# A layer of modulated attention, linear recurrence and gated feed-forward with caches

A Trainium2 kernel in raw Bass, and a series of changes to it. Each change is traced through the code, then its result is given.

The kernel runs one layer over 512 prompt and 64 sample columns as a raw program for five engines. The sync engine streams weight blocks into four `raw` slots, the Activation engine copies each into `w_hi`, the vector engine puts the remainder in `w_lo`, and the tensor engine multiplies both parts into banks of `ps`. The phases are `ada` (8 turns), `qkv` (8 heads), `lru` (8 turns), `out` (4 turns) and the feed-forward part (48 tiles in 8 groups). Each of the first four phases runs its first turn or turns straight, with integer indices, and the rest in a hardware loop with a register index. Order between engines, and most order between dependent instructions of one engine, comes from counted semaphores such as `blk_used`, `hi_done`, `lo_done` and one per hand-over of a buffer.

## The inputs

The reference program's inputs, by name, type and shape:

~~~text
x_prompt: float32 [1, 512, 2048]
x_sample: float32 [8, 8, 2048]
c_prompt: float32 [1, 2048]
c_sample: float32 [8, 2048]
cache_k: float32 [1, 80, 128, 8, 128]
cache_v: float32 [1, 80, 128, 8, 128]
page_table: int32 [8, 8]
state_lru_conv: float32 [1, 8, 3, 1024]
state_lru_h: float32 [1, 8, 1024]
state_ffn_conv: float32 [1, 8, 2, 12288]
w_ada: float32 [1, 2048, 12288]
b_ada: float32 [1, 12288]
g_norm1: float32 [1, 2048]
w_in: float32 [1, 2048, 5120]
g_q: float32 [1, 128]
g_k: float32 [1, 128]
b_sb: float32 [1, 8]
w_lru_conv: float32 [1, 4, 1024]
b_lru_conv: float32 [1, 1024]
w_lru_a: float32 [1, 8, 128, 128]
b_lru_a: float32 [1, 8, 128]
w_lru_x: float32 [1, 8, 128, 128]
b_lru_x: float32 [1, 8, 128]
lru_lambda: float32 [1, 1024]
w_out: float32 [1, 2048, 2048]
g_norm2: float32 [1, 2048]
w_up: float32 [1, 2048, 12288]
w_ffn_conv: float32 [1, 3, 12288]
b_ffn_conv: float32 [1, 12288]
w_down: float32 [1, 6144, 2048]
~~~

## The kernel

This version passes the check below. Parts that the changes do not touch are left out, as marked.

~~~python
from contextlib import ExitStack
import concourse.bass as bass
from concourse import mybir
F32 = mybir.dt.float32
F32R = mybir.dt.float32r
I32 = mybir.dt.int32
ALU = mybir.AluOpType
ACT = mybir.ActivationFunctionType
P = 128
D = 2048
KT = D // P
SEQ = 512
NB = 8
NS = 8
SAMP = NB * NS
T = SEQ + SAMP
HALF = T // 2
NH = 8
NL = 8
PAGES = 8
KB = 8
SLOTS = 4
NFF = 48
G = 6
NG = NFF // G
NM = 96
CB = 10
EPS = 1e-6
SCALE = float(P) ** -0.5
LRU_C = 8.0
V_BADA, V_G1, V_G2 = 0, 96, 112
V_LCW, V_LCB, V_BA, V_BX, V_LAM, V_GQ, V_GK = 128, 160, 168, 176, 184, 192, 193
V_FCW, V_FCB = 256, 544
B_ADA, B_QKV, B_LRU, B_OUT, B_FFN = 0, 64, 160, 256, 304
J0 = (0, 512, 896, 1152)
QW = (512, 384, 256, 128)
ZB = ((5, 0), (6, 0), (7, 0), (7, 256))
def wait(eng, sem, value):
    if not isinstance(value, int) or value > 0:
        eng.wait_ge(sem, value)
def turns(eng, n, body, straight=1):
    for i in range(straight):
        body(i)
    with eng.Fori(straight, n) as i:
        body(i)
def starts(i):
    return isinstance(i, int) and i == 0
def turn(base, i, per):
    return base + per * i, base // SLOTS + (per // SLOTS) * i
def ffn_up(g, j):
    return B_FFN + 40 * g + 4 * j, B_FFN // SLOTS + 10 * g + j
def ffn_down(g, m):
    return B_FFN + 40 * g + 24 + 4 * m, B_FFN // SLOTS + 10 * g + 6 + m
class Chain:
    def __init__(self, eng, sem):
        self.eng, self.sem, self.start, self.base, self.n = eng, sem, 0, 0, 0
    def enter(self, offset, per):
        self.base, self.per, self.n = offset + self.start, per, 0
    def leave(self):
        assert self.n == self.per, f"{self.n} steps, not {self.per}"
    def advance(self, total):
        self.start += total
    def step(self, ins):
        ins.then_inc(self.sem, 1)
        self.n += 1
    def settle(self):
        self.eng.wait_ge(self.sem, self.base + self.n)
    def link(self, ins):
        self.step(ins)
        self.settle()
def build(nc, x_prompt, x_sample, c_prompt, c_sample, cache_k, cache_v, page_table,
# ... lines 72 to 80 left out
    def sb(name, shape, dt=F32):
        return ctx.enter_context(nc.sbuf_tensor(name, shape, dt))
    def tmp(name, shape, dt=F32):
        return temps.enter_context(nc.sbuf_tensor(name, shape, dt))
    names = {}
    def sem(name):
        if name not in names:
            names[name] = ctx.enter_context(nc.semaphore(name))
        return names[name]
    x_save = nc.dram_tensor("x_save", (P, KT * T), F32, kind="Internal").ap()
    with ctx:
        act_hi = sb("act_hi", [P, KT, T], F32R)
        act_lo = sb("act_lo", [P, KT, T], F32R)
        X = sb("X", [P, KT, T])
# ... lines 95 to 180 left out
        ps = ctx.enter_context(nc.psum_tensor("ps", [P, 8, 512], F32))
        gps = [ps[:, 0:2, 0:HALF], ps[:, 2:4, 0:HALF]]
        def flat2(a):
            return a.rearrange("p (h n) -> p h n", h=2)
# ... lines 185 to 195 left out
        def _(sp):
            def load(u, k, view, row, nk, col):
                wait(sp, lo_done, u[0] + (k - SLOTS + 1))
                sp.dma_start(raw[k % SLOTS][:, 0:nk, :],
                             view[:, bass.ds(row, nk), bass.ds(col, P)]).then_inc(s_raw[k % SLOTS], 16)
            def tile(u, k, view, col):
                for h in range(2):
                    load(u, k + h, view, h * KB, KB, col)
# ... lines 204 to 209 left out
            def rows(t, p0, n, src):
                sp.dma_start(vr[p0:p0 + n, t, :], src).then_inc(vecs, 16)
# ... lines 212 to 234 left out
            def ada(i):
                u = turn(B_ADA, i, 8)
                for j in range(4):
                    tile(u, 2 * j, wa_v, 512 * i + 128 * j)
            turns(sp, 8, ada)
            def qkv(i):
                u = turn(B_QKV, i, 12)
                for j in range(3):
                    tile(u, 4 * j, wi_v, 128 * i + 1024 * j)
                    tile(u, 4 * j + 2, wa_v, 384 * i + (32 + j) * 128)
# ... lines 245 to 270 left out
            for t in range(5):
                sp.wait_ge(sem("y_even"), 2 * t + 2)
                sp.wait_ge(sem("y_odd"), 2 * t + 2)
                dst = y_prompt[0, t * P:(t + 1) * P, :] if t < 4 else y_sample.rearrange("b t d -> (b t) d")
                sp.dma_start(dst, yr[0:P if t < 4 else SAMP, t % 2, :]).then_inc(sem(f"y_stored{t % 2}"), 16)
            sp.wait_ge(sem("y_stored0"), 48)
            sp.wait_ge(sem("y_stored1"), 32)
        @block.tensor
        def _(pe):
            def ready(u, k):
                pe.wait_ge(lo_done, u[0] + (k + 1))
            def product(u, k, out, hi, lo, nk=KB, first=True, last=True, k0=0, each=None):
                ready(u, k)
                s = k % SLOTS
                for kk in range(nk):
                    if each is not None:
                        pe.wait_ge(each, k0 + kk + 1)
                    for w, xs in ((w_hi, (hi, lo)), (w_lo, (hi,))):
                        for x in xs:
                            for h in range(2):
                                mm = pe.matmul(out[:, h, :], w[s][:, kk, :], x[:, k0 + kk, h * HALF:(h + 1) * HALF],
                                               start=first and kk == 0 and w is w_hi and x is hi,
                                               stop=last and kk == nk - 1 and w is w_lo)
                mm.then_inc(blk_used, 1)
                return mm
# ... lines 296 to 319 left out
            pe.wait_ge(sem("c_taken"), 1)
            pe.wait_ge(sem("vecs_taken"), 3)
            XB = ((5, 7), (6, 3))
            def squares(k, first, last, ready_sem):
                pe.wait_ge(ready_sem, k + 1)
                for h in range(2):
# ... lines 326 to 342 left out
            def ada(i):
                u = turn(B_ADA, i, 8)
                wait(pe, sem("bank4_taken"), i)
                for j in range(4):
                    ada_chunk(u, 2 * j, j)
            turns(pe, 8, ada)
            def scores(i):
                pe.wait_ge(sem("qk_ready"), i)
                pe.wait_ge(sem("rk_taken"), i)
                wait(pe, sem("o_taken"), i - 1)
                for j in range(4):
                    b, c = ZB[j]
                    pe.matmul(ps[:, b, c:c + QW[j]], kf[:, j * P:(j + 1) * P], qf[:, j * P:SEQ], start=True, stop=True)
                pe.matmul(ps[0:SAMP, 4, 384:384 + SAMP], kf[:, SEQ:T], qf[:, SEQ:T], start=True, stop=True) \
                  .then_inc(sem("scores_mm"), 1)
# ... lines 358 to 375 left out
            def weigh(i):
                pe.wait_ge(sem("w_ready"), i)
                pe.wait_ge(sem("vn_taken"), i)
                for j in range(4):
                    mm = pe.matmul(ps[:, 7, j * P:SEQ], vn[:, j, :], wt[:, J0[j]:J0[j] + QW[j]],
                                   start=j == 0, stop=j == 3)
                mm.then_inc(sem("o_mm"), 1)
            def head_squares(b0, src, out_sem):
                for h in range(2):
                    mm = pe.matmul(ps[:, b0 + h, 0:HALF], neg_ones[:], src[:, h * HALF:(h + 1) * HALF],
                                   start=True, stop=True)
                mm.then_inc(out_sem, 1)
            def qkv(i):
                u = turn(B_QKV, i, 12)
                first = starts(i)
                wait(pe, sem("v_out"), i)
                each = sem("x1_ready") if first else None
                product(u, 0, gps[0], act_hi, act_lo, last=False, each=each)
                product(u, 1, gps[0], act_hi, act_lo, first=False, k0=KB, each=each)
                pe.wait_ge(sem("bank4_taken"), i + 8)
                ada_chunk(u, 2, 0)
                if not first:
                    scores(i)
                wait(pe, sem("rq_taken"), i)
                product(u, 4, gps[1], act_hi, act_lo, last=False)
                product(u, 5, gps[1], act_hi, act_lo, first=False, k0=KB)
                ada_chunk(u, 6, 1)
                if not first:
                    sums(i)
                pe.wait_ge(sem("q_out"), 2 * i + 2)
                product(u, 8, gps[0], act_hi, act_lo, last=False)
                pe.wait_ge(sem("k_out"), 2 * i + 2)
                if not first:
                    turn_kv(i)
                product(u, 9, gps[0], act_hi, act_lo, first=False, k0=KB)
                ada_chunk(u, 10, 2)
                if not first:
                    weigh(i)
                    pe.wait_ge(sem("kn_taken"), i)
                head_squares(2, sqq, sem("ssq_mm"))
                head_squares(5, sqk, sem("ssk_mm"))
            turns(pe, NH, qkv, 2)
            pe.wait_ge(sem("bank4_taken"), 16)
            pe.wait_ge(sem("rq_taken"), NH)
            scores(NH)
            sums(NH)
            turn_kv(NH)
            weigh(NH)
            pe.wait_ge(sem("o_taken"), NH)
            pe.wait_ge(sem("self_sp_ready"), 1)
            pe.matmul(ps[0:SAMP, 7, :], neg_later[0:SAMP, 0:SAMP], zs[0:SAMP].rearrange("p h q -> p (h q)"),
                      start=True, stop=True).then_inc(sem("self_mm"), 1)
            pe.wait_ge(sem("self_done"), 1)
            def turn_k(i, s, a):
                if a == 0:
                    pe.wait_ge(sem(f"k_loaded{s % 2}"), 64 * i + 16 * (s // 2 + 1))
                wait(pe, sem(("ka_taken", "kb_taken")[a]), 8 * i + s)
                for h in range(4):
                    mm = pe.transpose(ps[:, 5 + a, h * P:(h + 1) * P], kpg[s % 2][:, 4 * a + h, :], ident[:])
# ... lines 435 to 450 left out
            def lru(i):
                u = turn(B_LRU, i, 12)
                wait(pe, sem("r_taken"), i)
                product(u, 0, gps[0], act_hi, act_lo, last=False)
                wait(pe, sem("o2_taken"), i)
                pages(i, 0)
                product(u, 1, gps[0], act_hi, act_lo, first=False, k0=KB)
                pe.wait_ge(sem("bank4_taken"), i + 17)
                ada_chunk(u, 2, 0)
                ada_chunk(u, 4, 1)
                pages(i, 4)
                wait(pe, sem("i_taken"), i)
                product(u, 6, gps[1], act_hi, act_lo, last=False)
                pe.wait_ge(sem("spc_ready"), i + 1)
# ... lines 465 to 491 left out
            turns(pe, NL, lru)
            def sum2(m, slot, first, last):
                pe.wait_ge(sem("sq2_ready"), m + 1)
                for h in range(2):
# ... lines 496 to 498 left out
            def out(i):
                u = turn(B_OUT, i, 12)
                first = isinstance(i, int)
                for j in range(4):
                    wait(pe, sem("x2_ready"), 4 * i + (j - 1))
                    if first and j == 0:
                        pe.wait_ge(sem("r_taken"), NL)
                    if first and j == 1:
                        pe.wait_ge(sem("i_taken"), NL)
                    k = (0, 2, 6, 8)[j]
                    each = sem("mix_ready") if first and j == 0 else None
                    product(u, k, gps[j % 2], act_hi, act_lo, last=False, each=each)
                    product(u, k + 1, gps[j % 2], act_hi, act_lo, first=False, k0=KB, each=each)
                    if j % 2:
                        if j == 1:
                            pe.wait_ge(sem("bank4_taken"), i + 25)
                        ada_chunk(u, k + 2, j // 2)
                    if not first or j:
                        sum2(4 * i + (j - 1), (j + 1) % 2, first and j == 1, False)
            turns(pe, 4, out)
            sum2(KT - 1, 1, False, True)
            pe.wait_ge(sem("ffn_state_loaded"), 16)
# ... lines 521 to 528 left out
            def up_tile(g, j, each=None):
                u, nt = ffn_up(g, j), G * g + j
                wait(pe, sem("gate_out"), 3 * nt)
                if not isinstance(g, int) or g:
                    pe.wait_ge(sem("y_taken"), KT * g)
                product(u, 0, gps[0], act_hi, act_lo, last=False, each=each)
                product(u, 1, gps[0], act_hi, act_lo, first=False, k0=KB, each=each)
                if each is not None:
                    pe.wait_ge(sem("cv_taken"), 3)
                    pe.wait_ge(sem("lnew_taken"), 2)
                wait(pe, sem("value_out"), 3 * nt)
                product(u, 2, gps[1], act_hi, act_lo, last=False)
                product(u, 3, gps[1], act_hi, act_lo, first=False, k0=KB)
            def down(g):
                pe.wait_ge(sem("gate_out"), 3 * G * g + 3 * G)
                pe.wait_ge(sem("value_out"), 3 * G * g + 3 * G)
                pe.wait_ge(sem("g_ready"), G * g + G)
                def four(m):
                    u = ffn_down(g, m)
                    for c in range(4):
                        if not isinstance(m, int) or m or c >= 2:
                            pe.wait_ge(sem("y_taken"), KT * g + 4 * m + c - 1)
                        product(u, c, gps[c % 2], g_hi, g_lo, nk=G)
                four(0)
                with pe.Fori(1, 4) as m:
                    four(m)
            up_tile(0, 0, each=sem("x3_ready"))
            with pe.Fori(1, G) as j:
                up_tile(0, j)
            down(0)
            with pe.Fori(1, NG) as g:
                with pe.Fori(0, G) as j:
                    up_tile(g, j)
                down(g)
            pe.wait_ge(sem("y_taken"), KT * NG)
            pe.wait_ge(sem("cv_saved"), 4 * NFF)
            n = 0
            for t in range(5):
                w = P if t < 4 else SAMP
                for q in range(4):
                    if n >= 8:
                        pe.wait_ge(sem("y_odd" if n % 2 else "y_even"), (n - 8) // 2 + 1)
                    for k in range(4):
                        mm = pe.transpose(ps[0:w, n % 8, k * P:(k + 1) * P], X[:, 4 * q + k, t * P:t * P + w], ident[:])
                    mm.then_inc(sem("y_turned"), 1)
                    n += 1
            cvf = cv[:].rearrange("p r m -> p (r m)")
            for q in range(4):
                pe.wait_ge(sem("y_odd" if n % 2 else "y_even"), (n - 8) // 2 + 1)
                for k in range(4):
                    t = 4 * q + k
# ... lines 580 to 585 left out
        def _(act):
            ch = Chain(act, sem("act_steps"))
            def hi(u, k):
                s = k % SLOTS
                wait(act, blk_used, u[0] + (k - SLOTS + 1))
                act.wait_ge(s_raw[s], 16 * u[1] + 16 * (k // SLOTS + 1))
                act.activation(w_hi[s][:], raw[s][:], ACT.Copy).then_inc(hi_done, 1)
            def used(u, k):
                act.wait_ge(blk_used, u[0] + k)
# ... lines 595 to 600 left out
            act.wait_ge(sem("vecs_turned"), 1)
            act.activation(vec[:, 0:512], ps[:, 1, :], ACT.Copy).then_inc(sem("vecs_taken"), 1)
            act.activation(vec[:, 512:640], ps[:, 2, 0:P], ACT.Copy).then_inc(sem("vecs_taken"), 1)
            u = turn(B_ADA, 0, 8)
            for k in range(SLOTS):
                hi(u, k)
            act.wait_ge(sem("c_taken"), 1)
            for k in range(KT):
# ... lines 609 to 614 left out
                act.activation(sq[:, k % 2, :], X[:, k, :], ACT.Square).then_inc(sem("sq_ready"), 1)
            act.dma_start(x_save, X[:].rearrange("p k n -> p (k n)")).then_inc(sem("x_saved"), 16)
            act.wait_ge(sem("squares_used"), KT)
            ch.enter(0, 1)
# ... lines 619 to 621 left out
            def ada(i):
                u = turn(B_ADA, i, 8)
                for k in range(8):
                    hi(u, k + SLOTS)
            turns(act, 8, ada)
            for k in range(KT):
                act.wait_ge(sem("hp_ready"), k + 1)
                act.activation(act_hi[:, k, 0:SEQ], hp[k % 2], ACT.Identity, bias=mod[:, k, 8:9]).then_inc(sem("x1_hi"), 1)
                if k == 0:
                    act.wait_ge(sem("hs_ready"), 1)
                    act.activation(act_hi[:, :, SEQ:T], mod_t.rearrange("p (k n) -> p k n", n=SAMP), ACT.Copy) \
                       .then_inc(sem("x1_hi_s"), 1)
            act.wait_ge(sem("vecs_taken"), 3)
            act.wait_ge(sem("x_saved"), 16)
            def softplus_part(i):
                act.wait_ge(sem("z_taken"), i)
                ch.link(act.activation(wt[:], zf[:], ACT.Abs))
                ch.link(act.activation(wt[:], wt[:], ACT.Exp, scale=-1.0))
                act.activation(wt[:], wt[:], ACT.Ln, bias=1.0).then_inc(sem("lz_ready"), 1)
            def weights(i):
                act.wait_ge(sem("arg_ready"), i)
                act.activation(wt[:], zf[:], ACT.Exp).then_inc(sem("w_exp"), 1)
            def take_v(i):
                act.wait_ge(sem("kv_turned"), i)
                wait(act, sem("o_mm"), i - 1)
                wait(act, sem("v_stored"), 16 * i - 16)
                act.activation(vn[:], ps[:, 2, :].rearrange("p (t d) -> p t d", d=P), ACT.Copy).then_inc(sem("vn_taken"), 1)
            def take_o(i):
                act.wait_ge(sem("o_mm"), i)
                act.activation(X[:, bass.ds(i - 1, 1), 0:SEQ].rearrange("p a n -> p (a n)"), ps[:, 7, :], ACT.Copy).then_inc(sem("o_taken"), 1)
            def qkv(i):
                u, prev = turn(B_QKV, i, 12), not starts(i)
                hi(u, 4)
                hi(u, 5)
                used(u, 2)
                wait(act, sem("qk_ready"), i)
                act.activation(flat2(sqq[:]), gps[0], ACT.Square).then_inc(sem("q_out"), 1)
                act.activation(flat2(qraw[:]), gps[0], ACT.Copy).then_inc(sem("q_out"), 1)
                hi(u, 6)
                hi(u, 7)
                if prev:
                    ch.enter(2 * i - 2, 2)
                    softplus_part(i)
                    ch.leave()
                hi(u, 8)
                hi(u, 9)
                used(u, 6)
                act.activation(flat2(sqk[:]), gps[1], ACT.Square).then_inc(sem("k_out"), 1)
                act.activation(flat2(kraw[:]), gps[1], ACT.Copy).then_inc(sem("k_out"), 1)
                hi(u, 10)
                hi(u, 11)
                if prev:
                    weights(i)
                hi(u, 12)
                if prev:
                    take_v(i)
                hi(u, 13)
                used(u, 10)
                act.activation(flat2(vf[:]), gps[0], ACT.Copy).then_inc(sem("v_out"), 1)
                hi(u, 14)
                hi(u, 15)
                if prev:
                    take_o(i)
                for src, b0, mm, rd, done in ((sqq, 2, "ssq_mm", "rq_taken", "rq_ready"),
                                              (sqk, 5, "ssk_mm", "rk_taken", "rk_ready")):
                    act.wait_ge(sem(mm), i + 1)
                    act.activation(flat2(src[:]), ps[:, b0:b0 + 2, 0:HALF], ACT.Ln, bias=eps[:], scale=-1.0 / P) \
                       .then_inc(sem(rd), 1)
                    act.wait_ge(sem(rd), i + 1)
                    act.activation(src[:], src[:], ACT.Exp, scale=-0.5).then_inc(sem(done), 1)
            turns(act, NH, qkv, 2)
            ch.advance(2 * NH - 2)
            ch.enter(0, 2)
            softplus_part(NH)
            ch.leave()
            ch.advance(2)
            weights(NH)
            take_v(NH)
            take_o(NH)
            zsf = zs[0:SAMP].rearrange("p h q -> p (h q)")
            ch.enter(0, 5)
            act.wait_ge(sem("self_z"), 1)
            ch.link(act.activation(wself[:], zsf, ACT.Abs))
            ch.link(act.activation(wself[:], wself[:], ACT.Exp, scale=-1.0))
            act.activation(wself[:], wself[:], ACT.Ln, bias=1.0).then_inc(sem("self_l"), 1)
            act.wait_ge(sem("self_arg"), 1)
            act.activation(wself[:], spc[0:SAMP, :], ACT.Exp).then_inc(sem("self_w"), 1)
            lam = vec[:, V_LAM:V_LAM + NL]
            ch.link(act.activation(c8[:, 0, :], lam, ACT.Abs))
            ch.link(act.activation(c8[:, 0, :], c8[:, 0, :], ACT.Exp, scale=-1.0))
            ch.link(act.activation(c8[:, 0, :], c8[:, 0, :], ACT.Ln, bias=1.0))
            ch.leave()
            ch.advance(5)
            act.activation(c8[:, 1, :], lam, ACT.Relu, scale=-1.0).then_inc(sem("c8_parts"), 1)
            def recurrence(i):
                act.wait_ge(sem("c8_ready"), 1)
                act.wait_ge(sem("r_taken"), i)
                act.wait_ge(sem("lnew_saved"), 2 * i)
                act.wait_ge(sem("xc_ready"), i)
                act.activation(Lc[:], La[:], ACT.Exp, scale=c8[:, 0, bass.ds(i - 1, 1)]).then_inc(sem("a_ready"), 1)
                act.activation(xlp[:, 3:3 + T], La[:], ACT.Tanh, scale=c8[:, 1, bass.ds(i - 1, 1)]).then_inc(sem("a_ready"), 1)
                act.wait_ge(sem("m2_ready"), i)
                act.activation(xlp[:, 3:3 + T], xlp[:, 3:3 + T], ACT.Sqrt).then_inc(sem("m_ready"), 1)
            def take_keys(i, s):
                act.wait_ge(sem("ka_turned"), 8 * i + (s + 1))
                wait(act, sem("ka_used"), 8 * i + s)
                act.activation(kt_[0][:], ps[:, 5, :].rearrange("p (h k) -> p h k", k=P), ACT.Copy).then_inc(sem("ka_taken"), 1)
            def lru(i):
                u = turn(B_LRU, i, 12)
                if not isinstance(i, int):
                    recurrence(i)
                    ch.enter(2 * i, 2)
                else:
                    ch.enter(0, 2)
                hi(u, 4)
# ... lines 737 to 739 left out
                used(u, 2)
                wait(act, sem("lru_done"), i)
                act.activation(xlp[:, 3:3 + HALF], ps[:, 0, 0:HALF], ACT.Copy).then_inc(sem("xl_out"), 1)
                act.activation(xlp[:, 3 + HALF:3 + SEQ], ps[:, 1, 0:SEQ - HALF], ACT.Copy).then_inc(sem("xl_out"), 1)
# ... lines 744 to 762 left out
                act.wait_ge(sem("r_mm"), i + 1)
                act.activation(flat2(La[:]), gps[0], ACT.Sigmoid, bias=vec[:, bass.ds(V_BA + i, 1)]).then_inc(sem("r_taken"), 1)
                act.wait_ge(sem("i_mm"), i + 1)
                act.activation(flat2(Lb[:]), gps[1], ACT.Sigmoid, bias=vec[:, bass.ds(V_BX + i, 1)]).then_inc(sem("i_taken"), 1)
                act.wait_ge(sem("o2_mm"), i + 1)
                act.activation(X[:, 0:NH, bass.ds(SEQ + NS * i, NS)], ps[:, 7, 0:NH * NS].rearrange("p (h q) -> p h q", q=NS),
                               ACT.Copy).then_inc(sem("o2_taken"), 1)
            turns(act, NL, lru)
            ch.advance(2 * NL)
            recurrence(NL)
            act.wait_ge(blk_used, B_OUT)
            act.wait_ge(sem("o_taken"), NH)
            act.wait_ge(sem("o2_taken"), NL)
            for k in range(KT):
                if k == KT - 1:
                    act.wait_ge(sem("lru_done"), NL)
                act.activation(act_hi[:, k, :], X[:, k, :], ACT.Copy).then_inc(sem("mix_hi"), 1)
            def out(i):
                u = turn(B_OUT, i, 12)
                for j in range(4):
                    k = (0, 2, 6, 8)[j]
                    hi(u, k + 4)
                    hi(u, k + 5)
                    if j % 2:
                        hi(u, k + 6)
                        hi(u, k + 7)
                    act.wait_ge(sem("x2_ready"), 4 * i + (j + 1))
                    wait(act, sem("sq2_used"), 4 * i + (j - 1))
                    act.activation(sq2[:, j % 2, :], X[:, bass.ds(4 * i + j, 1), :].rearrange("p a n -> p (a n)"), ACT.Square) \
                       .then_inc(sem("sq2_ready"), 1)
            turns(act, 4, out)
            act.wait_ge(sem("sq2_used"), KT)
            act.activation(flat2(rs2[:]), ps[:, 5:7, 0:HALF], ACT.Ln, bias=eps[:], scale=-1.0 / D).then_inc(sem("rs2_taken"), 1)
# ... lines 796 to 808 left out
            def take_up(u, which, nt, done):
                wait(act, sem("cv_saved"), 4 * nt)
                wait(act, sem("g_ready"), nt)
                b0 = 2 * which
                act.activation(up[which][:, 2:2 + HALF], ps[:, b0, 0:HALF], ACT.Copy).then_inc(done, 1)
# ... lines 814 to 816 left out
            def up_tile(g, j):
                u, nt = ffn_up(g, j), G * g + j
                hi(u, 4)
                hi(u, 5)
                used(u, 2)
                take_up(u, 0, nt, sem("gate_out"))
                hi(u, 6)
                hi(u, 7)
                used(u, 4)
                take_up(u, 1, nt, sem("value_out"))
                act.wait_ge(sem("gate_conv"), nt + 1)
                act.activation(uc[0][:], uc[0][:], ACT.Gelu_apprx_tanh).then_inc(sem("gelu_done"), 1)
                act.wait_ge(sem("gp_ready"), nt + 1)
                act.activation(g_hi[:, bass.ds(j, 1), :].rearrange("p a n -> p (a n)"), gp[:], ACT.Copy).then_inc(sem("g_hi_ready"), 1)
            def down(g, last):
                def four(m, end=False):
                    u = ffn_down(g, m)
                    if not end:
                        for c in range(4):
                            hi(u, c + 4)
                with act.Fori(0, 3) as m:
                    four(m)
                four(3, last)
# ... lines 840 to 864 left out
        def _(dve):
            ch = Chain(dve, sem("dve_steps"))
            def lo(u, k):
                s = k % SLOTS
                dve.wait_ge(hi_done, u[0] + (k + 1))
                dve.tensor_tensor(w_lo[s][:], raw[s][:], w_hi[s][:].bitcast(F32), ALU.subtract).then_inc(lo_done, 1)
# ... lines 871 to 884 left out
            dve.wait_ge(sem("vecs_turned"), 1)
            dve.tensor_copy(lst[:], ps[:, 3, 0:256]).then_inc(sem("vecs_taken"), 1)
            u = turn(B_ADA, 0, 8)
            for k in range(SLOTS):
                lo(u, k)
            for k in range(KT):
                dve.wait_ge(sem("x_turned"), k + 1)
                dve.tensor_copy(X[:, k, SEQ:T], ps[:, (7, 3)[k % 2], 0:SAMP]).then_inc(sem("x_taken_s"), 1)
            dve.wait_ge(sem("vecs_taken"), 3)
            dve.wait_ge(sem("bias_loaded"), 16)
            dve.wait_ge(sem("consts"), 1)
            def ada(i):
                u = turn(B_ADA, i, 8)
                for k in range(8):
                    lo(u, k + SLOTS)
                take_mod(u, 8, 4, 4 * i, i)
# ... lines 901 to 937 left out
            def softplus(i):
                dve.wait_ge(sem("scores_mm"), i)
                hb = bias_h[:, bass.ds(i - 1, 1)]
                for b, j0, n in ((5, 0, 512), (6, 512, 384), (7, 896, 384)):
                    ins = dve.tensor_scalar(zf[:, j0:j0 + n], ps[:, b, 0:n], SCALE, hb, ALU.mult, ALU.add)
                ins.then_inc(sem("z_taken"), 1)
                dve.wait_ge(sem("z_taken"), i)
                dve.wait_ge(sem("lz_ready"), i)
                dve.scalar_tensor_tensor(sp_[:], zf[:], 0.0, wt[:], ALU.max, ALU.add).then_inc(sem("sp_whole"), 1)
                dve.wait_ge(sem("sp_whole"), 2 * i - 1)
                dve.tensor_tensor(zf[:], zf[:], sp_[:], ALU.subtract).then_inc(sem("sp_whole"), 1)
                dve.wait_ge(sem("sp_whole"), 2 * i)
                for j in J0:
                    ins = dve.tensor_tensor(sp_[:, j:j + P], sp_[:, j:j + P], before[:], ALU.mult)
                ins.then_inc(sem("sp_ready"), 1)
            def log_weights(i):
                dve.wait_ge(sem("sums_mm"), i)
                dve.wait_ge(sem("sp_ready"), i)
                for b, j0, n in ((5, 0, 512), (6, 512, 384), (7, 896, 384)):
                    ins = dve.tensor_tensor(zf[:, j0:j0 + n], ps[:, b, 0:n], zf[:, j0:j0 + n], ALU.add)
                ins.then_inc(sem("arg_ready"), 1)
                dve.wait_ge(sem("w_exp"), i)
                for j in J0:
                    ins = dve.tensor_tensor(wt[:, j:j + P], wt[:, j:j + P], before[:], ALU.mult)
                ins.then_inc(sem("w_ready"), 1)
            def take_k(i):
                dve.wait_ge(sem("kv_turned"), i)
                if not isinstance(i, int) or i > 1:
                    dve.wait_ge(sem("k_stored"), 16 * i - 16)
                dve.tensor_copy(kn[:], ps[:, 3, :].rearrange("p (t d) -> p t d", d=P)).then_inc(sem("kn_taken"), 1)
            def take_sample(i):
                if not isinstance(i, int) or i > 1:
                    dve.wait_ge(sem("ks_stored"), 16 * i - 16)
                b4 = ps[0:SAMP, 4, :]
                h = bass.ds(i - 1, 1)
                dve.tensor_copy(vs[:, h, :].rearrange("p a d -> p (a d)"), b4[:, 128:256])
                dve.tensor_copy(ksn[:], b4[:, 256:384])
                dve.tensor_copy(zs[0:SAMP, h, :].rearrange("p a d -> p (a d)"), b4[:, 384:448]).then_inc(sem("bank4_taken"), 1)
            def qkv(i):
                u, prev = turn(B_QKV, i, 12), not starts(i)
                for k in range(4, 8):
                    lo(u, k)
                if prev:
                    softplus(i)
                for k in range(8, 12):
                    lo(u, k)
                if prev:
                    log_weights(i)
                lo(u, 12)
                if prev:
                    take_k(i)
                for k in range(13, 16):
                    lo(u, k)
                take_mod(u, 12, 3, 32 + 3 * i, 8 + i, done=not prev)
                if prev:
                    take_sample(i)
                dve.wait_ge(sem("rq_ready"), i + 1)
                dve.scalar_tensor_tensor(qf[:], qraw[:], vec[:, V_GQ:V_GQ + 1], sqq[:], ALU.mult, ALU.mult) \
                   .then_inc(sem("qf_ready"), 1)
                dve.wait_ge(sem("qf_ready"), i + 1)
                dve.tensor_copy(qs[:, bass.ds(i, 1), :].rearrange("p a n -> p (a n)"), qf[:, SEQ:T])
                dve.wait_ge(sem("rk_ready"), i + 1)
                dve.scalar_tensor_tensor(kf[:], kraw[:], vec[:, V_GK:V_GK + 1], sqk[:], ALU.mult, ALU.mult) \
                   .then_inc(sem("qk_ready"), 1)
            turns(dve, NH, qkv, 2)
            softplus(NH)
            log_weights(NH)
            take_k(NH)
            take_sample(NH)
            dve.wait_ge(sem("x_saved"), 16)
            dve.wait_ge(sem("zs_zeroed"), 1)
            dve.wait_ge(sem("o_taken"), NH)
            dve.wait_ge(sem("v_stored"), 16 * NH)
            dve.wait_ge(sem("k_stored"), 16 * NH)
            dve.wait_ge(sem("ks_stored"), 16 * NH)
            dve.wait_ge(sem("bank4_taken"), 17)
            z3, zf_ = zs[0:SAMP], zs[0:SAMP].rearrange("p h q -> p (h q)")
            same3 = same[:].unsqueeze(1).to_broadcast([SAMP, NH, SAMP])
            ch.enter(0, 5)
            dve.scalar_tensor_tensor(z3, z3, SCALE, bias_h[0:SAMP, :].unsqueeze(2).to_broadcast([SAMP, NH, SAMP]),
                                     ALU.mult, ALU.add).then_inc(sem("self_z"), 1)
            dve.wait_ge(sem("self_z"), 1)
            dve.wait_ge(sem("self_l"), 1)
# ... lines 1021 to 1042 left out
            def recurrence(i):
                n = i - 1
                xd = xlp[:, 3:3 + T]
                dve.wait_ge(sem("a_ready"), 2 * i)
                ch.link(dve.tensor_tensor(La[:], Lc[:], Lc[:], ALU.mult))
                dve.scalar_tensor_tensor(xd, La[:], 1.0, xd, ALU.add, ALU.mult).then_inc(sem("m2_ready"), 1)
                dve.wait_ge(sem("i_taken"), i)
                ch.link(dve.tensor_tensor(Lb[:], Lb[:], xc[:], ALU.mult))
                dve.wait_ge(sem("m_ready"), i)
                ch.link(dve.memset(xd[:, 0:1], 1.0))
                ch.link(dve.tensor_tensor(Lb[:], Lb[:], xd, ALU.mult))
                a_s = Lc[:, SEQ:T].rearrange("p (b t) -> p b t", t=NS)[:, :, 0:1]
                b_s = Lb[:, SEQ:T].rearrange("p (b t) -> p b t", t=NS)[:, :, 0:1]
                h0 = lst[:, 192:256].rearrange("p (b n) -> p b n", n=NL)[:, :, bass.ds(n, 1)]
                t8 = La[:, 0:NB].unsqueeze(2)
                ch.link(dve.tensor_tensor(t8, a_s, h0, ALU.mult))
                ch.link(dve.tensor_tensor(b_s, b_s, t8, ALU.add))
                ch.link(dve.memset(a_s, 0.0))
                ch.step(dve.tensor_tensor_scan(xc[:, 0:SEQ], Lc[:, 0:SEQ], Lb[:, 0:SEQ], 0.0, ALU.mult, ALU.add))
                ch.link(dve.tensor_tensor_scan(xc[:, SEQ:T], Lc[:, SEQ:T], Lb[:, SEQ:T], 0.0, ALU.mult, ALU.add))
                dve.tensor_copy(lnew[:, bass.ds(n + 216, 1)], xc[:, SEQ - 1:SEQ])
                dve.tensor_copy(lnew[:, 224:288].rearrange("p (b n) -> p b n", n=NL)[:, :, bass.ds(n, 1)],
                                xc[:, SEQ:T].rearrange("p (b t) -> p b t", t=NS)[:, :, NS - 1:NS])
                dve.tensor_tensor(X[:, bass.ds(n + NH, 1), :].rearrange("p a n -> p (a n)"), xc[:], gg[:], ALU.mult) \
                   .then_inc(sem("lru_done"), 1)
            def take_keys(i, s):
                dve.wait_ge(sem("kb_turned"), 8 * i + (s + 1))
                wait(dve, sem("kb_used"), 8 * i + s)
                dve.tensor_copy(kt_[1][:], ps[:, 6, :].rearrange("p (h k) -> p h k", k=P)).then_inc(sem("kb_taken"), 1)
            RS, LS = 9, 17
            def lru(i):
# ... lines 1074 to 1110 left out
                ch.step(dve.tensor_tensor(zc[:], zc[:], spc[:], ALU.subtract))
                wait(dve, sem("o2_mm"), i)
                ch.link(dve.tensor_copy(suf[:, 448:512].rearrange("p (h q) -> p h q", q=NS), zs[:, :, bass.ds(NS * i, NS)]))
                for s in range(6, -1, -1):
# ... lines 1115 to 1132 left out
            ch.advance(RS)
            dve.wait_ge(sem("lru_done"), NL)
            for k in range(KT):
                dve.wait_ge(sem("mix_hi"), k + 1)
# ... lines 1137 to 1203 left out
            def up_tile(g, j):
                u, nt = ffn_up(g, j), G * g + j
                ch.enter(12 * nt, 12)
                lo(u, 4)
                lo(u, 5)
                convolve(0, nt, sem("gate_out"), sem("gate_conv"))
                lo(u, 6)
                lo(u, 7)
                convolve(1, nt, sem("value_out"), sem("value_conv"))
                dve.wait_ge(sem("value_conv"), nt + 1)
                dve.wait_ge(sem("gelu_done"), nt + 1)
                dve.tensor_tensor(gp[:], uc[0][:], uc[1][:], ALU.mult).then_inc(sem("gp_ready"), 1)
                dve.wait_ge(sem("gp_ready"), nt + 1)
                dve.wait_ge(sem("g_hi_ready"), nt + 1)
                h = bass.ds(j, 1)
                dve.tensor_tensor(g_lo[:, h, :].rearrange("p a n -> p (a n)"), gp[:],
                                  g_hi[:, h, :].rearrange("p a n -> p (a n)").bitcast(F32), ALU.subtract).then_inc(sem("g_ready"), 1)
                ch.leave()
            def down(g, last):
                def four(m, end=False):
                    u = ffn_down(g, m)
                    for c in range(4):
                        if not end:
                            lo(u, c + 4)
                        mm = 4 * m + c
                        tiles = KT * g + mm
                        dve.wait_ge(blk_used, u[0] + (c + 1))
                        wait(dve, sem("y_taken"), tiles)
                        tile_ = X[:, bass.ds(mm, 1), :].rearrange("p a n -> p (a n)")
                        gt = mod[:, bass.ds(mm + 80, 1), :].rearrange("p a c -> p (a c)")
                        ts_ = tile_[:, SEQ:T].rearrange("p (b t) -> p b t", t=NS)
                        f, a = gated(mm, 2 * (c % 2), gt[:, 8:9], gt[:, 0:NB].unsqueeze(2), tile_, ts_,
                                     t64b[:, c % 2, :].rearrange("p (b t) -> p b t", t=NS), None)
                        dve.wait_ge(sem("gated_part"), tiles + (KT + 1))
                        f(*a).then_inc(sem("y_taken"), 1)
                four(0)
                with dve.Fori(1, 3) as m:
                    four(m)
                four(3, last)
# ... lines 1243 to 1269 left out
        def _(pool):
            def hold(name, value):
                wait(pool, sem(name), value)
                if not isinstance(value, int):
                    pool.sem_inc(sem("pool_waits"), 1)
# ... lines 1275 to 1297 left out
            pool.wait_ge(sem("x1_ready"), KT)
            pool.memset(zs[SAMP:P], 0.0).then_inc(sem("zs_zeroed"), 1)
            kpo = k_prompt[0, 0].rearrange("t p h d -> p t h d")
            vpo = v_prompt[0, 0].rearrange("t p h d -> p t h d")
            kso = k_sample[0].rearrange("b t h d -> (b t) h d")
            vso = v_sample[0].rearrange("b t h d -> (b t) h d")
            def store(i):
                h = bass.ds(i - 1, 1)
                hold("vn_taken", i)
                pool.dma_start(vpo[:, :, h, :].rearrange("p t h d -> p t (h d)"), vn[:]).then_inc(sem("v_stored"), 16)
                hold("kn_taken", i)
                pool.dma_start(kpo[:, :, h, :].rearrange("p t h d -> p t (h d)"), kn[:]).then_inc(sem("k_stored"), 16)
# ... lines 1310 to 1320 left out
            def page(i, s):
                return pool.value_load(pt[0:1, bass.ds(8 * i + s, 1)], min_val=0, max_val=npool - 1)
            def load(i, s, dst, src, name, free):
                v = page(i, s)
                hold(free, 8 * i + (s - 1))
                pool.dma_start(dst[s % 2][:].rearrange("p h d -> p (h d)"),
                               src[bass.ds(v, 1)].rearrange("n p c -> p (n c)")).then_inc(sem(f"{name}{s % 2}"), 16)
# ... lines 1328 to 1344 left out
            turns(pool, NL, lru)
            pool.wait_ge(sem("lru_done"), NL)
            pool.wait_ge(sem("o2_taken"), NL)
            pool.wait_ge(sem("vs_stored"), 16)
            pool.dma_start(str_[:], state_ffn_conv.rearrange("a b w (r c) -> (a b w r) c", c=P)
                           .rearrange("(j p) c -> p j c", p=P)).then_inc(sem("ffn_state_loaded"), 16)
            xs_v = x_save.rearrange("p (k n) -> p k n", n=T)
            pool.wait_ge(sem("x_saved"), 16)
            def residual(i):
                for j in range(4):
# ... lines 1355 to 1370 left out
            def save(which, nt, conv_sem, out_sem):
                pool.wait_ge(conv_sem, nt + 1)
                m = bass.ds(nt + NFF * which, 1)
                pool.tensor_copy(cv[:, 0:2, m], up[which][:, SEQ:SEQ + 2].unsqueeze(2)).then_inc(sem("cv_saved"), 1)
                pool.tensor_copy(cv[:, 2:18, m].rearrange("p (b w) c -> p b (w c)", w=2), up_s[which][:, :, 8:10]).then_inc(sem("cv_saved"), 1)
            def states(nt):
                save(0, nt, sem("gate_conv"), None)
                save(1, nt, sem("value_conv"), None)
# ... lines 1379 to 1389 left out
_INS = ['x_prompt', 'x_sample', 'c_prompt', 'c_sample', 'cache_k', 'cache_v', 'page_table',
# ... lines 1391 to 1394 left out
_OUTS = [(1, 512, 2048), (8, 8, 2048), (1, 1, 4, 128, 8, 128), (1, 1, 4, 128, 8, 128), (1, 8, 8, 8, 128),
         (1, 8, 8, 8, 128), (1, 1, 3, 1024), (1, 8, 3, 1024), (1, 1, 1024), (1, 8, 1024),
         (1, 1, 2, 12288), (1, 8, 2, 12288)]
def kernel(**inputs):
# ... lines 1399 to 1404 left out
    for name in _INS:
        a = _np.ascontiguousarray(inputs[name])
        arrays[f"in_{name}_dram"] = a
        args.append(nc.dram_tensor(f"in_{name}_dram", a.shape, _mybir.dt.from_np(a.dtype), kind="ExternalInput").ap())
    for i, shape in enumerate(_OUTS):
        args.append(nc.dram_tensor(f"out_{i}_dram", shape, F32, kind="ExternalOutput").ap())
# ... lines 1411 to 1414 left out
~~~

## The check

Each version is built for the chip and then run in the instruction-level simulator with its race detector on. The run must end, and the outputs must be finite and agree with the reference within bounds. A version can fail by a data race (a PSUM bank conflict among them), a semaphore race, a deadlock, NaN or inf, wrong values, a read of memory that it has not written, or a refusal by the build. The simulator fills memory that was never written with NaN and refuses most reads of bytes that still belong to an earlier tile.

## Change 1, to the kernel above

~~~diff
--- before.py
+++ after.py
@@ -38,13 +38,10 @@
 def wait(eng, sem, value):
     if not isinstance(value, int) or value > 0:
         eng.wait_ge(sem, value)
-def turns(eng, n, body, straight=1):
-    for i in range(straight):
+def turns(eng, n, body):
+    body(0)
+    with eng.Fori(1, n) as i:
         body(i)
-    with eng.Fori(straight, n) as i:
-        body(i)
-def starts(i):
-    return isinstance(i, int) and i == 0
 def turn(base, i, per):
     return base + per * i, base // SLOTS + (per // SLOTS) * i
 def ffn_up(g, j):
@@ -387,7 +384,7 @@
                 mm.then_inc(out_sem, 1)
             def qkv(i):
                 u = turn(B_QKV, i, 12)
-                first = starts(i)
+                first = isinstance(i, int)
                 wait(pe, sem("v_out"), i)
                 each = sem("x1_ready") if first else None
                 product(u, 0, gps[0], act_hi, act_lo, last=False, each=each)
@@ -414,7 +411,7 @@
                     pe.wait_ge(sem("kn_taken"), i)
                 head_squares(2, sqq, sem("ssq_mm"))
                 head_squares(5, sqk, sem("ssk_mm"))
-            turns(pe, NH, qkv, 2)
+            turns(pe, NH, qkv)
             pe.wait_ge(sem("bank4_taken"), 16)
             pe.wait_ge(sem("rq_taken"), NH)
             scores(NH)
@@ -631,7 +628,6 @@
                     act.wait_ge(sem("hs_ready"), 1)
                     act.activation(act_hi[:, :, SEQ:T], mod_t.rearrange("p (k n) -> p k n", n=SAMP), ACT.Copy) \
                        .then_inc(sem("x1_hi_s"), 1)
-            act.wait_ge(sem("vecs_taken"), 3)
             act.wait_ge(sem("x_saved"), 16)
             def softplus_part(i):
                 act.wait_ge(sem("z_taken"), i)
@@ -643,14 +639,17 @@
                 act.activation(wt[:], zf[:], ACT.Exp).then_inc(sem("w_exp"), 1)
             def take_v(i):
                 act.wait_ge(sem("kv_turned"), i)
-                wait(act, sem("o_mm"), i - 1)
-                wait(act, sem("v_stored"), 16 * i - 16)
+                if isinstance(i, int) and i == 1:
+                    pass
+                else:
+                    act.wait_ge(sem("o_mm"), i - 1)
+                    act.wait_ge(sem("v_stored"), 16 * i - 16)
                 act.activation(vn[:], ps[:, 2, :].rearrange("p (t d) -> p t d", d=P), ACT.Copy).then_inc(sem("vn_taken"), 1)
             def take_o(i):
                 act.wait_ge(sem("o_mm"), i)
                 act.activation(X[:, bass.ds(i - 1, 1), 0:SEQ].rearrange("p a n -> p (a n)"), ps[:, 7, :], ACT.Copy).then_inc(sem("o_taken"), 1)
             def qkv(i):
-                u, prev = turn(B_QKV, i, 12), not starts(i)
+                u, prev = turn(B_QKV, i, 12), not isinstance(i, int)
                 hi(u, 4)
                 hi(u, 5)
                 used(u, 2)
@@ -689,7 +688,7 @@
                        .then_inc(sem(rd), 1)
                     act.wait_ge(sem(rd), i + 1)
                     act.activation(src[:], src[:], ACT.Exp, scale=-0.5).then_inc(sem(done), 1)
-            turns(act, NH, qkv, 2)
+            turns(act, NH, qkv)
             ch.advance(2 * NH - 2)
             ch.enter(0, 2)
             softplus_part(NH)
@@ -715,7 +714,6 @@
             act.activation(c8[:, 1, :], lam, ACT.Relu, scale=-1.0).then_inc(sem("c8_parts"), 1)
             def recurrence(i):
                 act.wait_ge(sem("c8_ready"), 1)
-                act.wait_ge(sem("r_taken"), i)
                 act.wait_ge(sem("lnew_saved"), 2 * i)
                 act.wait_ge(sem("xc_ready"), i)
                 act.activation(Lc[:], La[:], ACT.Exp, scale=c8[:, 0, bass.ds(i - 1, 1)]).then_inc(sem("a_ready"), 1)
@@ -772,7 +770,6 @@
             recurrence(NL)
             act.wait_ge(blk_used, B_OUT)
             act.wait_ge(sem("o_taken"), NH)
-            act.wait_ge(sem("o2_taken"), NL)
             for k in range(KT):
                 if k == KT - 1:
                     act.wait_ge(sem("lru_done"), NL)
@@ -974,7 +971,7 @@
                 dve.tensor_copy(ksn[:], b4[:, 256:384])
                 dve.tensor_copy(zs[0:SAMP, h, :].rearrange("p a d -> p (a d)"), b4[:, 384:448]).then_inc(sem("bank4_taken"), 1)
             def qkv(i):
-                u, prev = turn(B_QKV, i, 12), not starts(i)
+                u, prev = turn(B_QKV, i, 12), not isinstance(i, int)
                 for k in range(4, 8):
                     lo(u, k)
                 if prev:
@@ -999,7 +996,7 @@
                 dve.wait_ge(sem("rk_ready"), i + 1)
                 dve.scalar_tensor_tensor(kf[:], kraw[:], vec[:, V_GK:V_GK + 1], sqk[:], ALU.mult, ALU.mult) \
                    .then_inc(sem("qk_ready"), 1)
-            turns(dve, NH, qkv, 2)
+            turns(dve, NH, qkv)
             softplus(NH)
             log_weights(NH)
             take_k(NH)
~~~

The change runs `qkv` straight only for turn 0 on the three engines, rewrites `take_v`'s conditions, and deletes the Activation engine's waits on `vecs_taken`, `r_taken` and `o2_taken`. Two things are to be checked: whether `recurrence` reads `La` only after the `Sigmoid` that writes it has completed, and whether the `mix_hi` copies read `X` only after the `o2_taken` writes to its sample columns have completed.

In `lru(i)` the Activation engine fills `La` with a `Sigmoid` that increments `r_taken`, then issues a `Sigmoid` into `Lb` and a copy into `X`. Looped turn 1 opens with `recurrence(1)`, whose `Exp` reads `La` behind `c8_ready` at 1, `lnew_saved` at 2 and `xc_ready` at 1. None of these counts the `Sigmoid`. The tensor engine waits on `r_taken`, but its next products reach Activation through `blk_used` in `hi(u, 4)`, after `recurrence(i)`.

The Trainium skill's page "VectorE: DVE Perf Modes" treats a same-engine read after a write as needing a semaphore, so the `Exp` is unordered. Neighbouring ACTIVATEs overlap by about 93 ns and two stand between, so by that figure a chip would be unharmed; the check's rule is broken.

The eighth `o2_taken` copy stands ahead of `recurrence(NL)` on a strict FIFO queue. There `m2_ready` at 8 follows the vector engine's wait for `a_ready` at 16, raised by a `Tanh` behind that copy, so `mix_hi` reads finished columns. The race is on `La`.

Verdict: it fails with a data race.

Result: the version failed with a data race.

~~~text
RaceCondition: Single-core race (core 0)
READ(La) without proper synchronization with prior op WRITE(La) which is Activation instruction #377, but this READ is only synchronized with Activation instructions through #372.
Prior Instruction I-6448 : ACT Activation wait:S[r_mm]>=1 out=[dt.float32@La_set:[[576, 128], [1, 576]]] in=[dt.float32@ps_set:[[4096, 128], [512, 2], [1, 288]], dt.float32@vec_set+168:[[640, 128], [1, 1]], 1, 0] func=ActivationFunctionType.Sigmoid  update:S[r_taken]++1
Current Instruction I-6469 : ACT Activation out=[dt.float32@Lc_set:[[576, 128], [1, 576]]] in=[dt.float32@La_set:[[576, 128], [1, 576]], 0, dt.float32@c8_set:R[Activation_tmp_6467][[16, 128], [1, 1]], 0] func=ActivationFunctionType.Exp  update:S[a_ready]++1
~~~

## Change 2, to the kernel above

~~~diff
--- before.py
+++ after.py
@@ -631,7 +631,6 @@
                     act.wait_ge(sem("hs_ready"), 1)
                     act.activation(act_hi[:, :, SEQ:T], mod_t.rearrange("p (k n) -> p k n", n=SAMP), ACT.Copy) \
                        .then_inc(sem("x1_hi_s"), 1)
-            act.wait_ge(sem("vecs_taken"), 3)
             act.wait_ge(sem("x_saved"), 16)
             def softplus_part(i):
                 act.wait_ge(sem("z_taken"), i)
~~~

The change deletes the Activation engine's wait for `vecs_taken` to reach 3, which stood just before its wait on `x_saved`. Two things are to be checked: whether every later Activation read of `vec` is still ordered after the two copies that fill it, and whether the bank reads counted by `vecs_taken` are still ordered before later writes to those banks of `ps`.

`vec` is filled by two Activation copies, and each adds 1 to `vecs_taken`; the vector engine's copy into `lst` adds the third. The tensor engine has its own `pe.wait_ge(sem("vecs_taken"), 3)` ahead of `turns(pe, 8, ada)`, whose products raise `blk_used` from 0 to `B_QKV`, 64. In Activation's `ada(0)`, `hi(u, 4)` waits for `blk_used` at 0 + (4 - 4 + 1) = 1. That increment sits on a matmul behind the tensor engine's wait, so both copies have completed before Activation leaves `ada`. The deleted line stood after `ada`, and so do the reads through `lam` and `bias=vec[:, bass.ds(V_BA + i, 1)]`.

The copies read banks 1 and 2 of `ps`, and the vector engine's reads bank 3. The tensor engine rewrites these banks through `gps` and `XB`, behind its own wait for 3. The printed Activation instructions read `ps` and none writes it, so no write to these banks needed its wait. The wait on `x_saved` still guards `X` before `take_o`.

Verdict: it passes the check.

Result: the version passed the check.

## Change 3, on top of change 2

~~~diff
--- before.py
+++ after.py
@@ -38,13 +38,10 @@
 def wait(eng, sem, value):
     if not isinstance(value, int) or value > 0:
         eng.wait_ge(sem, value)
-def turns(eng, n, body, straight=1):
-    for i in range(straight):
+def turns(eng, n, body):
+    body(0)
+    with eng.Fori(1, n) as i:
         body(i)
-    with eng.Fori(straight, n) as i:
-        body(i)
-def starts(i):
-    return isinstance(i, int) and i == 0
 def turn(base, i, per):
     return base + per * i, base // SLOTS + (per // SLOTS) * i
 def ffn_up(g, j):
@@ -387,7 +384,7 @@
                 mm.then_inc(out_sem, 1)
             def qkv(i):
                 u = turn(B_QKV, i, 12)
-                first = starts(i)
+                first = isinstance(i, int)
                 wait(pe, sem("v_out"), i)
                 each = sem("x1_ready") if first else None
                 product(u, 0, gps[0], act_hi, act_lo, last=False, each=each)
@@ -414,7 +411,7 @@
                     pe.wait_ge(sem("kn_taken"), i)
                 head_squares(2, sqq, sem("ssq_mm"))
                 head_squares(5, sqk, sem("ssk_mm"))
-            turns(pe, NH, qkv, 2)
+            turns(pe, NH, qkv)
             pe.wait_ge(sem("bank4_taken"), 16)
             pe.wait_ge(sem("rq_taken"), NH)
             scores(NH)
@@ -561,7 +558,6 @@
                     up_tile(g, j)
                 down(g)
             pe.wait_ge(sem("y_taken"), KT * NG)
-            pe.wait_ge(sem("cv_saved"), 4 * NFF)
             n = 0
             for t in range(5):
                 w = P if t < 4 else SAMP
@@ -631,7 +627,6 @@
                     act.wait_ge(sem("hs_ready"), 1)
                     act.activation(act_hi[:, :, SEQ:T], mod_t.rearrange("p (k n) -> p k n", n=SAMP), ACT.Copy) \
                        .then_inc(sem("x1_hi_s"), 1)
-            act.wait_ge(sem("x_saved"), 16)
             def softplus_part(i):
                 act.wait_ge(sem("z_taken"), i)
                 ch.link(act.activation(wt[:], zf[:], ACT.Abs))
@@ -642,14 +637,17 @@
                 act.activation(wt[:], zf[:], ACT.Exp).then_inc(sem("w_exp"), 1)
             def take_v(i):
                 act.wait_ge(sem("kv_turned"), i)
-                wait(act, sem("o_mm"), i - 1)
-                wait(act, sem("v_stored"), 16 * i - 16)
+                if isinstance(i, int) and i == 1:
+                    pass
+                else:
+                    act.wait_ge(sem("o_mm"), i - 1)
+                    act.wait_ge(sem("v_stored"), 16 * i - 16)
                 act.activation(vn[:], ps[:, 2, :].rearrange("p (t d) -> p t d", d=P), ACT.Copy).then_inc(sem("vn_taken"), 1)
             def take_o(i):
                 act.wait_ge(sem("o_mm"), i)
                 act.activation(X[:, bass.ds(i - 1, 1), 0:SEQ].rearrange("p a n -> p (a n)"), ps[:, 7, :], ACT.Copy).then_inc(sem("o_taken"), 1)
             def qkv(i):
-                u, prev = turn(B_QKV, i, 12), not starts(i)
+                u, prev = turn(B_QKV, i, 12), not isinstance(i, int)
                 hi(u, 4)
                 hi(u, 5)
                 used(u, 2)
@@ -688,7 +686,7 @@
                        .then_inc(sem(rd), 1)
                     act.wait_ge(sem(rd), i + 1)
                     act.activation(src[:], src[:], ACT.Exp, scale=-0.5).then_inc(sem(done), 1)
-            turns(act, NH, qkv, 2)
+            turns(act, NH, qkv)
             ch.advance(2 * NH - 2)
             ch.enter(0, 2)
             softplus_part(NH)
@@ -714,7 +712,6 @@
             act.activation(c8[:, 1, :], lam, ACT.Relu, scale=-1.0).then_inc(sem("c8_parts"), 1)
             def recurrence(i):
                 act.wait_ge(sem("c8_ready"), 1)
-                act.wait_ge(sem("r_taken"), i)
                 act.wait_ge(sem("lnew_saved"), 2 * i)
                 act.wait_ge(sem("xc_ready"), i)
                 act.activation(Lc[:], La[:], ACT.Exp, scale=c8[:, 0, bass.ds(i - 1, 1)]).then_inc(sem("a_ready"), 1)
@@ -771,7 +768,6 @@
             recurrence(NL)
             act.wait_ge(blk_used, B_OUT)
             act.wait_ge(sem("o_taken"), NH)
-            act.wait_ge(sem("o2_taken"), NL)
             for k in range(KT):
                 if k == KT - 1:
                     act.wait_ge(sem("lru_done"), NL)
@@ -973,7 +969,7 @@
                 dve.tensor_copy(ksn[:], b4[:, 256:384])
                 dve.tensor_copy(zs[0:SAMP, h, :].rearrange("p a d -> p (a d)"), b4[:, 384:448]).then_inc(sem("bank4_taken"), 1)
             def qkv(i):
-                u, prev = turn(B_QKV, i, 12), not starts(i)
+                u, prev = turn(B_QKV, i, 12), not isinstance(i, int)
                 for k in range(4, 8):
                     lo(u, k)
                 if prev:
@@ -998,13 +994,11 @@
                 dve.wait_ge(sem("rk_ready"), i + 1)
                 dve.scalar_tensor_tensor(kf[:], kraw[:], vec[:, V_GK:V_GK + 1], sqk[:], ALU.mult, ALU.mult) \
                    .then_inc(sem("qk_ready"), 1)
-            turns(dve, NH, qkv, 2)
+            turns(dve, NH, qkv)
             softplus(NH)
             log_weights(NH)
             take_k(NH)
             take_sample(NH)
-            dve.wait_ge(sem("x_saved"), 16)
-            dve.wait_ge(sem("zs_zeroed"), 1)
             dve.wait_ge(sem("o_taken"), NH)
             dve.wait_ge(sem("v_stored"), 16 * NH)
             dve.wait_ge(sem("k_stored"), 16 * NH)
~~~

The change runs `qkv` straight only for turn 0, rewrites `take_v`'s conditions, and deletes waits on `cv_saved`, `x_saved`, `r_taken`, `o2_taken` and `zs_zeroed`. Two things are to be checked: whether the transfer into `x_save` has finished reading `X` before `take_o` overwrites it, and whether the last writes to `cv` have landed before the tensor engine transposes it.

`act.dma_start(x_save, ...)` reads all of `X` and adds 16 to `x_saved` once it has finished; issuing it does not hold the queue. In looped turn 1 of `qkv`, `take_o(1)` writes `X[:, 0, 0:SEQ]` after `o_mm` reaches 1. That count comes from `weigh(1)`, which follows `w_ready` and `vn_taken`, steps of the attention and not of the transfer. The diff removes the waits on `x_saved` from Activation and the vector engine. Pool's `pool.wait_ge(sem("x_saved"), 16)` stands behind `lru_done` at 8, long after `take_o(1)`. The write to `X` may overtake the transfer's read.

Each of 48 tiles adds 4 to `cv_saved`. `take_up` asks for 4 * 47 = 188 in the last tile, so the four writes up to 192 lose their order before the transposes. `recurrence` also loses `r_taken`, the count of the `Sigmoid` into `La`, which its `Exp` reads. Both faults lie after `qkv`, in `lru` and behind the feed-forward part, so the race on `X` is met first.

Verdict: it fails with a data race.

Result: the version failed with a data race.

~~~text
RaceCondition: Single-core race (core 0)
WRITE(X) without proper synchronization with prior op READ(X) that updates x_saved to 16, but this WRITE only waited on x_saved >= 0. The prior op is SDMA packets on HWDGE queue of Activation (qActDynamicHW) engines 0,1,2,3,4,5,6,7,8,9,10,11,12,13,14,15 (#0 on engine 0).
Prior Instruction I-6041 : ACT DMACopy out=[dt.float32@x_save_set:[[9216, 128], [1, 9216]]] in=[dt.float32@X_set:[[9216, 128], [1, 9216]]] queue=qActDynamicHW mode=Copy oob_is_err=True cce_op=AluOpType.bypass single_packet=False ant_dge_precooked=True  update:S[x_saved]+=16
Current Instruction I-6330 : ACT Activation out=[dt.float32@X_set:R[Activation_tmp_6328][[9216, 128], [1, 512]]] in=[dt.float32@ps_set+3584:[[4096, 128], [1, 512]], 0, 1, 0] func=ActivationFunctionType.Copy  update:S[o_taken]++1
~~~

## Change 4, to the kernel above

~~~diff
--- before.py
+++ after.py
@@ -38,13 +38,10 @@
 def wait(eng, sem, value):
     if not isinstance(value, int) or value > 0:
         eng.wait_ge(sem, value)
-def turns(eng, n, body, straight=1):
-    for i in range(straight):
+def turns(eng, n, body):
+    body(0)
+    with eng.Fori(1, n) as i:
         body(i)
-    with eng.Fori(straight, n) as i:
-        body(i)
-def starts(i):
-    return isinstance(i, int) and i == 0
 def turn(base, i, per):
     return base + per * i, base // SLOTS + (per // SLOTS) * i
 def ffn_up(g, j):
@@ -387,7 +384,7 @@
                 mm.then_inc(out_sem, 1)
             def qkv(i):
                 u = turn(B_QKV, i, 12)
-                first = starts(i)
+                first = isinstance(i, int)
                 wait(pe, sem("v_out"), i)
                 each = sem("x1_ready") if first else None
                 product(u, 0, gps[0], act_hi, act_lo, last=False, each=each)
@@ -414,7 +411,7 @@
                     pe.wait_ge(sem("kn_taken"), i)
                 head_squares(2, sqq, sem("ssq_mm"))
                 head_squares(5, sqk, sem("ssk_mm"))
-            turns(pe, NH, qkv, 2)
+            turns(pe, NH, qkv)
             pe.wait_ge(sem("bank4_taken"), 16)
             pe.wait_ge(sem("rq_taken"), NH)
             scores(NH)
@@ -643,14 +640,17 @@
                 act.activation(wt[:], zf[:], ACT.Exp).then_inc(sem("w_exp"), 1)
             def take_v(i):
                 act.wait_ge(sem("kv_turned"), i)
-                wait(act, sem("o_mm"), i - 1)
-                wait(act, sem("v_stored"), 16 * i - 16)
+                if isinstance(i, int) and i == 1:
+                    pass
+                else:
+                    act.wait_ge(sem("o_mm"), i - 1)
+                    act.wait_ge(sem("v_stored"), 16 * i - 16)
                 act.activation(vn[:], ps[:, 2, :].rearrange("p (t d) -> p t d", d=P), ACT.Copy).then_inc(sem("vn_taken"), 1)
             def take_o(i):
                 act.wait_ge(sem("o_mm"), i)
                 act.activation(X[:, bass.ds(i - 1, 1), 0:SEQ].rearrange("p a n -> p (a n)"), ps[:, 7, :], ACT.Copy).then_inc(sem("o_taken"), 1)
             def qkv(i):
-                u, prev = turn(B_QKV, i, 12), not starts(i)
+                u, prev = turn(B_QKV, i, 12), not isinstance(i, int)
                 hi(u, 4)
                 hi(u, 5)
                 used(u, 2)
@@ -689,7 +689,7 @@
                        .then_inc(sem(rd), 1)
                     act.wait_ge(sem(rd), i + 1)
                     act.activation(src[:], src[:], ACT.Exp, scale=-0.5).then_inc(sem(done), 1)
-            turns(act, NH, qkv, 2)
+            turns(act, NH, qkv)
             ch.advance(2 * NH - 2)
             ch.enter(0, 2)
             softplus_part(NH)
@@ -772,7 +772,6 @@
             recurrence(NL)
             act.wait_ge(blk_used, B_OUT)
             act.wait_ge(sem("o_taken"), NH)
-            act.wait_ge(sem("o2_taken"), NL)
             for k in range(KT):
                 if k == KT - 1:
                     act.wait_ge(sem("lru_done"), NL)
@@ -974,7 +973,7 @@
                 dve.tensor_copy(ksn[:], b4[:, 256:384])
                 dve.tensor_copy(zs[0:SAMP, h, :].rearrange("p a d -> p (a d)"), b4[:, 384:448]).then_inc(sem("bank4_taken"), 1)
             def qkv(i):
-                u, prev = turn(B_QKV, i, 12), not starts(i)
+                u, prev = turn(B_QKV, i, 12), not isinstance(i, int)
                 for k in range(4, 8):
                     lo(u, k)
                 if prev:
@@ -999,7 +998,7 @@
                 dve.wait_ge(sem("rk_ready"), i + 1)
                 dve.scalar_tensor_tensor(kf[:], kraw[:], vec[:, V_GK:V_GK + 1], sqk[:], ALU.mult, ALU.mult) \
                    .then_inc(sem("qk_ready"), 1)
-            turns(dve, NH, qkv, 2)
+            turns(dve, NH, qkv)
             softplus(NH)
             log_weights(NH)
             take_k(NH)
~~~

The change runs `qkv` straight only for turn 0 on the three engines, rewrites the conditions in `take_v`, and deletes the Activation engine's wait on `o2_taken` before the `mix_hi` copies. Two things are to be checked: whether the waits in `take_v` have the right targets when turn 1 runs inside the loop, and whether the `mix_hi` copies read `X` only after its last sample columns are written.

`turns` calls `qkv` with the integer 0 and then with a register from 1 to 7, so `isinstance(i, int)` singles out turn 0 on each engine. Inside the loop `take_v` takes its `else` branch: `o_mm` at i - 1 and `v_stored` at 16 * i - 16. Turn 1 asks for 0 and 0, which hold at once; turn 7 asks for 6 and 96; `take_v(NH)` asks for 7 and 112. `weigh` adds 1 to `o_mm` after reading `vn`, and `store` adds 16 to `v_stored`, so `vn` is overwritten only when both readers of the earlier head are done.

The eighth copy counted by `o2_taken` is queued ahead of `recurrence(NL)`. There Activation waits for `m2_ready` at 8. The vector engine raises it after `dve.wait_ge(sem("a_ready"), 2 * i)` at 16, and the sixteenth increment belongs to a `Tanh` behind the copy. The Trainium skill's page "PSUM — Partial Sum Buffer" calls this queue strict FIFO, with attached increments firing on completion, so the copy has landed before `mix_hi` starts.

Verdict: it passes the check.

Result: the version passed the check.

## Change 5, on top of change 4

~~~diff
--- before.py
+++ after.py
@@ -558,7 +558,6 @@
                     up_tile(g, j)
                 down(g)
             pe.wait_ge(sem("y_taken"), KT * NG)
-            pe.wait_ge(sem("cv_saved"), 4 * NFF)
             n = 0
             for t in range(5):
                 w = P if t < 4 else SAMP
@@ -772,6 +771,7 @@
             recurrence(NL)
             act.wait_ge(blk_used, B_OUT)
             act.wait_ge(sem("o_taken"), NH)
+            act.wait_ge(sem("o2_taken"), NL)
             for k in range(KT):
                 if k == KT - 1:
                     act.wait_ge(sem("lru_done"), NL)
~~~

The change deletes the tensor engine's wait on `cv_saved` before the output transposes and restores the Activation engine's wait on `o2_taken` before the `mix_hi` copies. Two things are to be checked: whether the waits that remain order the last `save` writes to `cv` before the transposes that read it, and whether the `o2_taken` wait orders all sample-column writes to `X` before the `mix_hi` copies.

`save` makes two Pool writes to `cv`, and `states` calls it for gate and value, so each of the `NFF` = 48 tiles adds 4 to `cv_saved`, 192 in all. What still carries this count towards the tensor engine is `take_up`: `wait(act, sem("cv_saved"), 4 * nt)` asks for 188 at tile 47, and `down` then waits for `gate_out` at 144. Tile 47's own four writes start only after `gate_conv` (the first two) and `value_conv` (the last two) reach 48.

Behind `down` the tensor engine waits for `y_taken` at 16 * 8 = 128, raised by the vector engine's updates of `X`. Its waits on `y_even` and `y_odd` release banks of `ps`, which Pool cannot access. Writes 189 to 192 fill columns 47 and 95 of `cv`, and the transposes of `cvf` read every column, so they can meet these writes unfinished.

`o2_taken` gains 1 in each of 8 `lru` turns, one per 8 sample columns, and the restored wait asks for 8, so the `mix_hi` copies are ordered. The race is between Pool's last writes of `cv` and the transposes.

Verdict: it fails with a data race.

Result: the version failed with a data race.

~~~text
RaceCondition: Single-core race (core 0)
READ(cv) without proper synchronization with prior op WRITE(cv) which is Pool instruction #418, but this READ is only synchronized with Pool instructions through #417.
Prior Instruction I-10700 :  PL TensorCopy out=[dt.float32@cv_set:R[Pool_tmp_10703][[1728, 128], [96, 2]]] in=[dt.float32@up0_set+512:[[594, 128], [1, 2]]]  update:S[cv_saved]++1
Current Instruction I-5912 :  PE Matmult wait:S[y_even]>=7 out=[dt.float32@ps_set+2048:[[4096, 128], [1, 128]]] in=[dt.float32@ident_set:[[128, 128], [1, 128]], dt.float32@cv_set:[[1728, 128], [1, 128]]] start_tensor_calc=True stop_tensor_calc=True is_transpose=True tile_size=(128, 128) tile_position=(0, 0) 
~~~

## Change 6, on top of change 4

~~~diff
--- before.py
+++ after.py
@@ -715,7 +715,6 @@
             act.activation(c8[:, 1, :], lam, ACT.Relu, scale=-1.0).then_inc(sem("c8_parts"), 1)
             def recurrence(i):
                 act.wait_ge(sem("c8_ready"), 1)
-                act.wait_ge(sem("r_taken"), i)
                 act.wait_ge(sem("lnew_saved"), 2 * i)
                 act.wait_ge(sem("xc_ready"), i)
                 act.activation(Lc[:], La[:], ACT.Exp, scale=c8[:, 0, bass.ds(i - 1, 1)]).then_inc(sem("a_ready"), 1)
@@ -772,6 +771,7 @@
             recurrence(NL)
             act.wait_ge(blk_used, B_OUT)
             act.wait_ge(sem("o_taken"), NH)
+            act.wait_ge(sem("o2_taken"), NL)
             for k in range(KT):
                 if k == KT - 1:
                     act.wait_ge(sem("lru_done"), NL)
~~~

The change deletes the wait on `r_taken` at the head of the Activation engine's `recurrence` and restores its wait on `o2_taken` before the `mix_hi` copies. Two things are to be checked: whether the `mix_hi` copies read `X` only after its sample columns are written, and whether the waits left in `recurrence` order the `Sigmoid` write of `La` before the `Exp` that reads it.

Each of the 8 `lru` turns copies 8 sample columns into `X` and adds 1 to `o2_taken`. The restored `act.wait_ge(sem("o2_taken"), NL)` asks for 8 ahead of the first `mix_hi` copy, so all 64 columns are finished there.

`La` is written at the end of `lru(0)` by a `Sigmoid` that adds 1 to `r_taken`. `lru(1)` begins with `recurrence(1)`, where `Exp` reads `La` into `Lc`. In front of it stand `c8_ready` at 1, `lnew_saved` at 2 and `xc_ready` at 1, and none of them is raised by the `Sigmoid`. Activation's waits in `lru(0)` for `i_mm` and `o2_mm` are for tensor work issued before that engine's turn 1 wait on `r_taken`, so they carry nothing back.

The Trainium skill's page "VectorE: DVE Perf Modes" treats a same-engine read after a write as needing a semaphore, and this pair has lost its own. Two ACTIVATEs stand between, and neighbours overlap by about 93 ns, so by that figure a chip would be unharmed; the race detector's rule is broken on `La`.

Verdict: it fails with a data race.

Result: the version failed with a data race.

~~~text
RaceCondition: Single-core race (core 0)
READ(La) without proper synchronization with prior op WRITE(La) which is Activation instruction #377, but this READ is only synchronized with Activation instructions through #372.
Prior Instruction I-6449 : ACT Activation wait:S[r_mm]>=1 out=[dt.float32@La_set:[[576, 128], [1, 576]]] in=[dt.float32@ps_set:[[4096, 128], [512, 2], [1, 288]], dt.float32@vec_set+168:[[640, 128], [1, 1]], 1, 0] func=ActivationFunctionType.Sigmoid  update:S[r_taken]++1
Current Instruction I-6470 : ACT Activation out=[dt.float32@Lc_set:[[576, 128], [1, 576]]] in=[dt.float32@La_set:[[576, 128], [1, 576]], 0, dt.float32@c8_set:R[Activation_tmp_6468][[16, 128], [1, 1]], 0] func=ActivationFunctionType.Exp  update:S[a_ready]++1
~~~
